# A change to a kernel

A Trainium2 kernel in raw Bass. Each change is traced through the code before it is run; then its result is given, and at the end why.

## The inputs

From the reference program:

~~~python
D_MODEL = 1024
BATCH = 1
SEQ = 512
DEPTH = 2
GRID_W = 64
CHUNK = 128
Q_BLOCK = 128
D_A = D_MODEL // 2
H_A = 8
HD_A = D_A // H_A
D_B = D_MODEL // 2
HEAD_DIM = 64
H_B = D_B // HEAD_DIM
KV_HEADS = 2
Q_PER_KV = H_B // KV_HEADS
D_KV = KV_HEADS * HEAD_DIM
ROPE_AXIS_DIM = HEAD_DIM // 2
ROPE_THETA = 10000.0
EPS = 1e-6
SPLITS = (D_A, D_A, D_A, D_B, D_KV, D_KV, D_B)
D_IN = sum(SPLITS)
D_MIX = D_A + D_B
DEPTH_2 = 1
N_META = 16
BLOCK = 128
PAD = BLOCK - N_META
SB_HEADS = 8
SB_WIDTH = SB_HEADS * HEAD_DIM
SWA_Q_HEADS = 16
SWA_KV_HEADS = 2
SWA_GROUP = SWA_Q_HEADS // SWA_KV_HEADS
SWA_WIDTH = SWA_Q_HEADS * HEAD_DIM
SWA_KV_WIDTH = SWA_KV_HEADS * HEAD_DIM
WINDOW = 128
RMS_EPS = 1e-6
SPLITS_2 = (SB_WIDTH, SB_WIDTH, SB_WIDTH, SWA_WIDTH, SWA_KV_WIDTH, SWA_KV_WIDTH, SB_WIDTH, SWA_WIDTH, D_MODEL, D_MODEL)
IN_COLS = sum(SPLITS_2)
_drawn_inputs = setup_inputs
def setup_inputs(seed=0):
    out = dict(first_inputs(seed))
    for name, value in second_inputs(seed + 1).items():
        if name != "x":
            out[name + "_2"] = value
    return out
def setup_inputs(seed=0):
    import zlib
    import numpy as np
    out = dict(_drawn_inputs(seed))
    spreads = {}
    factors = {'ln_a_b': 3.499,
     'q_norm_g': 8.0,
     'k_norm_g': 8.0,
     'meta_tokens_2': 4.277,
     'norm_gain_2': 8.0,
     'attn_sinks_2': 8.0,
     'final_norm_gain_2': 2.711}
    for name, (base, spread) in spreads.items():
        noise = np.random.default_rng([zlib.crc32(name.encode()), seed]).standard_normal(out[name].shape)
        drawn = base * np.exp(spread * noise) if base else spread * noise
        out[name] = __import__('jax').numpy.asarray(drawn.astype(out[name].dtype))
    for name, factor in factors.items():
        out[name] = (out[name] * factor).astype(out[name].dtype)
    return out
~~~

## The kernel

This version passes the check below. Parts that the changes do not touch are left out, as marked.

~~~python
import numpy as np
import concourse.bass as bass
from concourse import mybir
from contextlib import ExitStack
F32 = mybir.dt.float32
F32R = mybir.dt.float32r
ALU = mybir.AluOpType
ACT = mybir.ActivationFunctionType
AX = mybir.AxisListType
I32 = mybir.dt.int32
P = 128
SEQ, D = 512, 1024
NT, KT = SEQ // P, D // P
# ... lines 14 to 17 left out
DEPTH = 2
# ... lines 19 to 25 left out
SLABS = len(IN_SLABS) + OUT_SLABS
UNITS_BY_SLAB = [6, 8, 12, 16, 20, 22, 24, 26, 28, 30, 31, 32, 36, 40, 47, 48]
UNITS = 48
CREDIT = 5
FIRST_UNITS = [(0, 0), (0, 1), (1, 0), (1, 1), (0, 2), (0, 3), (1, 2), (1, 3)]
TILE_UNITS = [3, 4, 7, 8]
# ... lines 32 to 37 stand in the diff
META = 16
SB_Q, SB_K, SB_V, SW_Q, SW_K, SB_Z, SW_Z, G_SB, G_SW = 0, 512, 1024, 1536, 2560, 2816, 3328, 4352, 5376
HALF_K2 = (0, 1, 9, 10, 11, 12, 33, 34, 35, 36)
SLABS2 = [("w_in_2", SB_V, 8), ("w_in_2", SB_V + 256, 8)]
SLABS2 += [("w_in_2", SB_K, 8), ("w_in_2", SB_Q, 8), ("w_in_2", SB_Z, 8)]
SLABS2 += [("w_in_2", SB_K + 256, 8), ("w_in_2", SB_Q + 256, 8), ("w_in_2", SB_Z + 256, 8)]
SLABS2 += [("w_in_2", SW_K, 8)]
SLABS2 += [("w_in_2", SW_Q + 256 * i, 8) for i in range(4)] + [("w_in_2", SW_Z + 256 * i, 8) for i in range(4)]
SLABS2 += [("w_in_2", G_SB, 8), ("w_in_2", G_SW, 8), ("w_in_2", G_SB + 256, 8)]
SLABS2 += [("w_branch_sb_2", 0, 4), ("w_branch_swa_2", 0, 8)]
for i in range(1, 4):
    SLABS2 += [("w_in_2", G_SB + 256 * i, 8)] * (i > 1)
    SLABS2 += [("w_in_2", G_SW + 256 * i, 8), ("w_branch_sb_2", 256 * i, 4), ("w_branch_swa_2", 256 * i, 8)]
SLABS2 += [("w_out_2", 256 * i, 8) for i in range(4)]
# ... lines 52 to 55 left out
QK_SLAB = [3, 2, 3, 2, 6, 5, 6, 5]
QK_BANK = [4, 5, 6, 7, 5, 1, 5, 1]
GATE_UNIT = [16, 17, 23, 24]
# ... lines 59 to 65 stand in the diff
GATE_ENDS = [2, 5, 8, 11, 14]
GATE_SLAB_HI, GATE_SLAB_LOW = [3, 4, 6, 7], [4, 5, 7, 8]
BRANCH_HI, BRANCH_LOW = [9, 10], [12, 13]
Z_AT = [0, 512, 1024, 896]
# ... lines 70 to 77 left out
def build(nc, a, out):
    with ExitStack() as ctx:
        names = {}
        def sem(name):
            names[name] = ctx.enter_context(nc.semaphore(name))
            return names[name]
        at = [(nc.sbuf_base + 63) // 64 * 64]
        def sb(name, shape, dt=F32, offset=None):
            size = 4 * int(np.prod(shape[1:]))
            size = (size + 31) // 32 * 32
            if offset is None:
                offset = at[0]
                at[0] += size
                assert at[0] <= nc.sbuf_usable_end, (name, at[0], nc.sbuf_usable_end)
            t = nc.alloc_sbuf_tensor_at(name, shape, dt, offset=offset)
            return t
        def pad():
            at[0] += (origin - at[0]) % 512
        def region(size):
            at[0] += size
            assert at[0] <= nc.sbuf_usable_end, (at[0], nc.sbuf_usable_end)
            return at[0] - size
        KB = 1024
        ident = sb("ident", [P, P])
        origin = at[0]
# ... lines 103 to 111 stand in the diff
        fold = sb("fold", [P, 64])
        pad()
        row_gain = sb("row_gain", [P, D])
        r_gain = at[0]
        qk_gain = sb("qk_gain", [P, 2, HD])
        at[0] = r_gain + 2048
        r_sbias = at[0]
        sbias = sb("sbias", [P, 4, P])
        r_rope = at[0]
        rope = sb("rope", [P, 2, NT, HD])
        small = sb("small", [P, 256])
        base2 = at[0]
        r_y = region(16 * KB)
# ... lines 125 to 144 left out
        t1 = sb("t1", [P, SEQ], F32, r_z)
        t2 = sb("t2", [P, SEQ], F32, r_z + 2 * KB)
# ... lines 147 to 156 left out
        at[0] = base2
        r_ysb = at[0]
        ysb = sb("ysb", [P, 2, 4, SEQ], F32R)
        consts_r = sb("consts_r", [P, CONSTS - 8], F32R)
        small2 = sb("small2", [P, 256], F32, r_gain)
        rope_m = sb("rope_m", [META, 2, HD], F32, r_gain + KB)
        sink = sb("sink", [P, 16], F32, r_gain + 3 * KB // 2)
        sb_start = at[0]
# ... lines 165 to 177 left out
        sp_ = sb("sp", [P, 2, Z_ALL])
# ... lines 179 to 182 left out
        at[0] = sb_start
# ... lines 184 to 195 left out
        tok_start = at[0]
        tokw = sb("tokw", [P, NT, 1280])
        at[0] = tok_start
        pw = sb("pw", [P, 4, 2, 256])
        pwt = sb("pwt", [P, 2, 2, SEQ], F32R)
        assert at[0] <= tok_start + 20 * KB
        tz = sb("tz", [P, 2, SEQ], F32, tok_start + 20 * KB)
        tg = sb("tg", [P, 4, SEQ])
# ... lines 204 to 214 stand in the diff
            return tz[:, c % 2, :]
        def stick_bank(h, b):
            return 4 * (h % 2) + b
# ... lines 218 to 246 left out
        def wide(ap):
            return ap.rearrange("p (k a) n -> p k (a n)", a=2)
# ... lines 249 to 265 left out
        ps = ctx.enter_context(nc.psum_tensor("ps", [P, 8, SEQ], F32))
        O_BANK, T_BANK, F_BANK = 3, 4, 6
        x_loaded = [sem(f"x_loaded{t}") for t in range(NT)]
# ... lines 269 to 273 left out
        w_loaded = [sem(f"w_loaded{i}") for i in range(RING)]
# ... lines 275 to 277 left out
        whi_done = sem("whi_done")
        slab_split = sem("slab_split")
        unit_done = sem("unit_done")
# ... lines 281 to 306 left out
        ga_tanh = sem("ga_tanh")
        gb_tanh = sem("gb_tanh")
        gate_ready = sem("gate_ready")
# ... lines 310 to 323 stand in the diff
        hm_ready = sem("hm_ready")
        sv_hi, sv_lo = sem("sv_hi"), sem("sv_lo")
        z_tanh, gate_done = sem("z_tanh"), sem("gate_done")
# ... lines 327 to 333 left out
        w_lo = sem("w_lo")
        sbo_done, sbo_copied, sbo_read = sem("sbo_done"), sem("sbo_copied"), sem("sbo_read")
        ysb_ready = sem("ysb_ready")
        meta_sq, meta_step, meta_root = sem("meta_sq"), sem("meta_step"), sem("meta_root")
        km_masked, kt_done, km_hi, km_lo = sem("km_masked"), sem("kt_done"), sem("km_hi"), sem("km_lo")
# ... lines 339 to 346 stand in the diff
        tokm_copied = sem("tokm_copied")
        gate_slab_hi, branch_hi = sem("gate_slab_hi"), sem("branch_hi")
        rope2_done = sem("rope2_done")
# ... lines 350 to 358 left out
        g_tanh = sem("g_tanh")
        merged = sem("merged")
        sum_ready = sem("sum_ready")
        fin_sq, last_sum, last_ready = sem("fin_sq"), sem("last_sum"), sem("last_ready")
        last_gained = sem("last_gained")
        fin_ready = sem("fin_ready")
        block = ctx.enter_context(nc.Block())
        @block.sync
        def _(sp):
            sp.dma_start(x[:, 0, 0:512], a["x"][0, 0:P, 0:512]).then_inc(x_loaded[0], 16)
            sp.dma_start(ident[:], a["ident"]).then_inc(const_loaded, 16)
            with sp.Fori(0, DEPTH) as l:
# ... lines 371 to 375 left out
                def w_in_slab(i):
                    col, w = IN_SLABS[i]
                    if i in HALF_K:
                        at_ = (col // 512 * 512 + (col // 256 % 2) * (4 * P * DIN1)) - D * DIN1
                        return bass.AP(a["w_in"].tensor, next_w_in + at_, [[DIN1, P], [P * DIN1, 4], [1, 512]])
                    return bass.AP(a["w_in"].tensor, next_w_in + (col - D * DIN1), [[DIN1, P], [P * DIN1, KT], [1, w]])
                def w_out_slab(i):
                    at_ = 512 * (i // 2) + (i % 2) * (4 * P * D) - D * D
                    return bass.AP(a["w_out"].tensor, next_w_out + at_, [[D, P], [P * D, 4], [1, 512]])
                def slab(i):
                    n = i - len(IN_SLABS)
                    w = 256 if n >= 0 else IN_SLABS[i][1]
                    src = w_out_slab(n) if n >= 0 else w_in_slab(i)
                    sp.wait_ge(slab_split, l * SLABS + i + 1)
                    sp.sem_inc(slab_asked, 1)
                    whole = n >= 0 or i in HALF_K
                    if i == 0:
                        for piece, loaded in enumerate((first_loaded, w_loaded[0])):
                            at_ = bass.AP(src.tensor, src.offset + 2 * piece * P * DIN1,
# ... lines 395 to 403 left out
                sp.wait_ge(tlo_done, l * 39)
# ... lines 405 to 407 left out
                sp.wait_ge(x_back, l * 4 + 4)
                sp.wait_ge(whi_done, l * SLABS + 2)
                g = lambda dst, src, **kw: sp.dma_start(dst, src, **kw).then_inc(gain_loaded, 16)
# ... lines 411 to 419 left out
                sp.wait_ge(vn_ready, l * 4 + 4)
                sp.dma_start(row_gain[:], rows_to_all(a["post_g"], row_at, D)).then_inc(post_loaded, 16)
                sp.wait_ge(xs_ready, l * 4 + 4)
                sp.dma_start(norm_gain[:], rows_to_all(a["norm_gains"], next_row_at, D)).then_inc(norm_loaded, 16)
                for i in range(9, SLABS):
                    slab(i)
            def slab2(j):
                name, col, n = SLABS2[j]
                src = a[name][0].rearrange("(k p) n -> p k n", p=P)
                dst = raw[j % RING][:, 0:n, :]
                if j in HALF_K2:
                    at_, k0 = col // 512 * 512, 4 * (col // 256 % 2)
                    src, dst = src[:, k0:k0 + 4, at_:at_ + 512], wide(raw[j % RING])
                else:
                    src = src[:, :, col:col + 256]
                sp.wait_ge(slab_split, DEPTH * SLABS + j + 1)
                if j == 0:
                    sp.dma_start(dst[:, 0:2, :], src[:, 0:2, :]).then_inc(first_loaded, 16)
                    sp.dma_start(dst[:, 2:4, :], src[:, 2:4, :]).then_inc(w_loaded[0], 16)
                else:
                    sp.dma_start(dst, src).then_inc(w_loaded[j % RING], 16)
            slab2(0)
            slab2(1)
            late = lambda dst, src, **kw: sp.dma_start(dst, src, **kw).then_inc(late_loaded, 16)
            sp.wait_ge(pv_done, 8 * DEPTH)
            late(pre_gain[:], bass.AP(a["norm_gains"].tensor, DEPTH * D, [[1, P], [P, KT]]),
                 allow_slow_non_contiguous=True)
            late(consts_f[:], a["consts"])
            sp.dma_start(meta_row[:], a["meta_tokens_2"]).then_inc(meta_loaded, 16)
            for c in range(2):
                late(rope[:, c, :, :], a["rope2"][c, META:, :].rearrange("(t p) d -> p t d", p=P))
            late(rope_m[:], a["rope2"][:, 0:META, :].rearrange("c p d -> p c d"))
# ... lines 452 to 464 stand in the diff
            pool.sem_inc(slab_split, RING)
            pool.memset(eps_tile, EPS).then_inc(pool_const, 1)
# ... lines 467 to 482 left out
            with pool.Fori(0, DEPTH) as l:
# ... lines 484 to 494 left out
                for t in range(NT):
                    v = vn_buffer(t)
                    pool.wait_ge(vn_scaled, l * 4 + t + 1)
                    pool.tensor_tensor(v, v, row_gain[:, 0:512], ALU.mult).then_inc(pch, 1)
# ... lines 499 to 542 left out
            pool.wait_ge(slab_split, DEPTH * SLABS + RING + 9)
# ... lines 544 to 546 left out
            for j in range(10, 18):
                if j in (13, 14):
                    continue
                if j == 15:
                    pool.wait_ge(slab_split, DEPTH * SLABS + RING + j)
# ... lines 552 to 557 left out
            def window_out_lo(w):
# ... lines 559 to 561 left out
                pool.tensor_tensor(qw[:, 4 * u + 1:4 * u + 4:2, q], yw[:, w % 2], qw[:, 4 * u:4 * u + 4:2, q].bitcast(F32),
                                   ALU.subtract).then_inc(ysw_ready, 1)
            def part_low(j, n, parts, hi_part):
                s, k = j % RING, slice(2 * n, 2 * n + 2)
                pool.wait_ge(hi_part, n + 1)
                ins = pool.tensor_tensor(wlo[s][:, k, :], raw[s][:, k, :], whi[s][:, k, :].bitcast(F32), ALU.subtract)
                if n == parts - 1:
                    ins.then_inc(slab_split, 1)
            pool.wait_ge(slab_split, DEPTH * SLABS + RING + 19)
            for w in range(16):
                nk = P + (META if w < 4 else P)
                pool.wait_ge(inv_ready, w + 1)
                for i in (2 * w, 2 * w + 1):
                    at_ = 128 + 4 * (i % 4)
                    pool.tensor_tensor(pw[:, i % 4, :, 0:nk], pw[:, i % 4, :, 0:nk],
                                       insert_dim(small2[:, at_:at_ + 2], 2, nk), ALU.mult).then_inc(pw_ready, 1)
# ... lines 578 to 581 left out
                if w in GATE_SLAB_LOW:
                    part_low(19, GATE_SLAB_LOW.index(w), 4, gate_slab_hi)
                if w in BRANCH_LOW:
                    part_low(20, BRANCH_LOW.index(w), 2, branch_hi)
            for w in (14, 15):
# ... lines 587 to 594 stand in the diff
                split2_lo(j)
            for t in range(NT):
                if t == 3:
                    pool.wait_ge(fin_sq, 4)
                    first = small2[:, 16:17]
                    pool.tensor_tensor(first, first, eps_tile[:, 0:1], ALU.add).then_inc(last_sum, 1)
                    pool.wait_ge(last_sum, 1)
                pool.wait_ge(fin_sq, t + 1 + t // 3)
                m = small2[:, 8 + t:9 + t]
                pool.tensor_tensor(m, m, small2[:, 16:17] if t == 3 else eps_tile[:, 0:1], ALU.add)\
                    .then_inc(pool_step, 1)
                pool.wait_ge(pool_step, 4 + 15 * DEPTH + t + 1)
                pool.tensor_tensor(small2[:, 12 + t:13 + t], m, minus_half[:, 0:1], ALU.pow).then_inc(fin_root, 1)
        N_DCH = a["N_DCH"]
        @block.scalar
        def _(act):
            act.dma_start(x[:, 0, 512:], a["x"][0, 0:P, 512:]).then_inc(x_loaded[0], 16)
            act.dma_start(norm_gain[:], rows_to_all(a["norm_gains"], 0, D)).then_inc(norm_loaded, 16)
            def split_hi(l, i):
# ... lines 614 to 616 left out
                act.wait_ge(w_loaded[s], l * (8 * SLABS) + 16 * (i // RING) + 16)
                before = UNITS_BY_SLAB[n - RING] + UNITS * (i // SLABS - (n < RING))
                act.wait_ge(unit_done, l * UNITS + before + CREDIT)
                if n == len(IN_SLABS):
                    act.activation(whi[s][:, 0:4, :], raw[s][:, 0:4, :], ACT.Copy).then_inc(mix_slab_hi, 1)
                    act.activation(whi[s][:, 4:8, :], raw[s][:, 4:8, :], ACT.Copy).then_inc(whi_done, 1)
                    return
                act.activation(whi[s][:, :, 0:w], raw[s][:, :, 0:w], ACT.Copy).then_inc(whi_done, 1)
            def first_slab_hi(l, i, piece):
                if piece == 0:
                    act.wait_ge(first_loaded, l * 16 + 16 * (i // SLABS) + 16)
                    act.wait_ge(unit_done, l * UNITS + UNITS_BY_SLAB[SLABS - RING] + UNITS * (i // SLABS - 1) + CREDIT)
                else:
                    act.wait_ge(w_loaded[0], l * (8 * SLABS) + 16 * (i // RING) + 16)
                k = slice(4 * piece, 4 * piece + 4)
                act.activation(whi[0][:, k, :], raw[0][:, k, :], ACT.Copy).then_inc(whi_done if piece else first_hi, 1)
# ... lines 633 to 817 left out
            base = DEPTH * UNITS + CREDIT
            def link(ins, n=1):
                sent[0] += n
                ins.then_inc(ach, 1)
                act.wait_ge(ach, sent[0])
            def split2(j):
                s, n = j % RING, SLABS2[j][2]
                act.wait_ge(w_loaded[s], 16 * (DEPTH * SLABS // RING + j // RING + 1))
                act.wait_ge(unit_done, base + (UNITS_BY_SLAB2[j - 2] if j >= 2 else (UNITS_BY_SLAB[14] - UNITS, 0)[j]))
                act.activation(whi[s][:, 0:n, :], raw[s][:, 0:n, :], ACT.Copy).then_inc(whi_done, 1)
            def unit(n):
                act.wait_ge(unit_done, base + n)
# ... lines 830 to 999 left out
            def part_hi(j, n, parts, hi_part):
                s, k = j % RING, slice(2 * n, 2 * n + 2)
                if n == 0:
                    act.wait_ge(w_loaded[s], 16 * (DEPTH * SLABS // RING + j // RING + 1))
                    act.wait_ge(unit_done, base + UNITS_BY_SLAB2[j - 2])
                ins = act.activation(whi[s][:, k, :], raw[s][:, k, :], ACT.Copy)
                ins.then_inc(hi_part, 1)
                if n == parts - 1:
                    act.wait_ge(hi_part, parts)
                    act.sem_inc(whi_done, 1)
# ... lines 1010 to 1021 left out
            for w in range(17):
# ... lines 1023 to 1036 left out
                if w in GATE_ENDS:
                    merge_tanh(1 + GATE_ENDS.index(w))
# ... lines 1039 to 1042 left out
            split2(22)
            split2(23)
            for g in range(1, 4):
                j = 17 + 4 * g
                for k in range(2) if g > 1 else (1,):
                    for c in (2 * g, 2 * g + 1):
                        unit(53 + 8 * g + 2 * k + c % 2 + 1)
                        act.wait_ge(merged, c - 1)
                        act.activation(gate_tile(c, k), ps[:, 4 + 2 * k + c % 2, :], ACT.Tanh, scale=0.5)\
# ... lines 1052 to 1075 stand in the diff
                link(dve.tensor_copy(hi, src))
                return dve.tensor_tensor(lo, src, hi.bitcast(F32), ALU.subtract)
            def normalise(l, ahead, t):
                dve.wait_ge(norm_loaded, l * 16 + ahead * 16 + 16)
                dve.wait_ge(norm_root, l * 4 + ahead * 4 + t + 1)
                dve.scalar_tensor_tensor(xs[:, t, :], x[:, t, :], norm_rs[:, t:t + 1], norm_gain[:], ALU.mult,
                                         ALU.mult).then_inc(xs_ready, 1)
            def first_slab_low(l, i, piece):
                if piece == 0:
                    dve.wait_ge(first_hi, l + i // SLABS + 1)
                else:
                    dve.wait_ge(whi_done, l * SLABS + i + 1)
                    dve.wait_ge(slab_split, l * SLABS + RING + i)
                k = slice(4 * piece, 4 * piece + 4)
                dve.tensor_tensor(wlo[0][:, k, :], raw[0][:, k, :], whi[0][:, k, :].bitcast(F32),
                                  ALU.subtract).then_inc(slab_split if piece else first_low, 1)
            def transposed_x(l, ahead, t, halves=(0, 1)):
                for half in halves:
                    dve.wait_ge(h_hi, l * 8 + ahead * 8 + 2 * t + half + 1)
                    k, n = slice(4 * half, 4 * half + 4), slice(t * P, t * P + P)
                    dve.tensor_tensor(hlo[:, k, n], ps[:, 2 * t + half, :].rearrange("p (k n) -> p k n", k=4),
                                      hhi[:, k, n].bitcast(F32), ALU.subtract).then_inc(h_ready, 1)
            def slab_low(l, i):
                s = i % RING
                w = IN_SLABS[i % SLABS][1] if i % SLABS < len(IN_SLABS) else 256
                dve.wait_ge(whi_done, l * SLABS + i + 1)
                dve.wait_ge(slab_split, l * SLABS + RING + i)
                dve.tensor_tensor(wlo[s][:, :, 0:w], raw[s][:, :, 0:w], whi[s][:, :, 0:w].bitcast(F32),
                                  ALU.subtract).then_inc(slab_split, 1)
            FIRST = 0
            dve.sem_inc(x_back, 4)
# ... lines 1107 to 1117 left out
            for l in range(DEPTH):
                transposed_x(l, 0, 3)
                count = [FIRST]
                def link(ins):
                    count[0] += 1
                    ins.then_inc(dch, 1)
                    dve.wait_ge(dch, l * N_DCH + count[0])
# ... lines 1125 to 1376 left out
            base = DEPTH * UNITS + CREDIT
            count = [FIRST]
            def link(ins):
                count[0] += 1
                ins.then_inc(dch, 1)
                dve.wait_ge(dch, l * N_DCH + count[0])
            def split(hi, lo, src):
                return parts(link, hi, lo, src)
            def low(lo, src, hi, scale=None):
                if scale is None:
                    return dve.tensor_tensor(lo, src, hi.bitcast(F32), ALU.subtract)
                return dve.scalar_tensor_tensor(lo, src, scale, hi.bitcast(F32), ALU.mult, ALU.subtract)
# ... lines 1389 to 1446 left out
            def slab2_low(j):
                dve.wait_ge(whi_done, DEPTH * SLABS + j + 1)
                dve.wait_ge(slab_split, DEPTH * SLABS + RING + j)
                low(wlo[j % RING][:], raw[j % RING][:], whi[j % RING][:]).then_inc(slab_split, 1)
# ... lines 1451 to 1591 left out
            def transposed_lo(w):
                for kb in range(2):
                    dve.wait_ge(tw_hi, 10 + 2 * w + kb + 1)
                    low(pwt[:, 1, kb, :], ps[:, 4 + kb, :], pwt[:, 0, kb, :]).then_inc(tw_lo, 1)
# ... lines 1596 to 1629 left out
            for w in range(18):
                if w < 16:
                    window_norm(w)
                if w == 0:
                    slab2_low(18)
# ... lines 1635 to 1637 left out
                    transposed_lo(w - 1)
                if w == 15:
                    slab2_low(21)
# ... lines 1641 to 1682 stand in the diff
                for k in range(n):
                    pe.matmul(out_ap, lhsT=lhi(k), rhs=rhi(k), start=first and k == 0, stop=False, skip_group_check=True)
                    pe.matmul(out_ap, lhsT=lhi(k), rhs=rlo(k), start=False, stop=False, skip_group_check=True)
                    m = pe.matmul(out_ap, lhsT=llo(k), rhs=rhi(k), start=False, stop=last and k == n - 1,
                                  skip_group_check=True)
                return m
# ... lines 1689 to 1696 left out
            pe.sem_inc(unit_done, CREDIT)
# ... lines 1698 to 1706 left out
            with pe.Fori(0, DEPTH) as l:
                def slab_here(i):
                    pe.wait_ge(slab_split, l * SLABS + RING + i + 1)
                def by_token(i, t, out_ap):
                    s, w = i % RING, IN_SLABS[i][1]
                    product(out_ap, lambda k: hhi[:, k, t * P:t * P + P], lambda k: hlo[:, k, t * P:t * P + P],
                            lambda k: whi[s][:, k, 0:w], lambda k: wlo[s][:, k, 0:w], KT).then_inc(unit_done, 1)
                def by_token_half(i, half, t, turned_between=None):
                    s = i % RING
                    hi, lo = wide(whi[s]), wide(wlo[s])
                    m = None
                    for at_ in (0, 2):
                        if at_ and turned_between is not None:
                            x_transposed(l, 0, turned_between)
                        if (i, t) == (0, 0):
                            pe.wait_ge(*((slab_split, l * SLABS + RING + 1) if at_ else (first_low, l + 1)))
# ... lines 1723 to 1726 left out
                    m.then_inc(unit_done, 1)
# ... lines 1728 to 1856 left out
                for i, t, piece in halves_of_two + [(i, t, None) for i, t in whole]:
# ... lines 1858 to 1872 left out
                    tt = slice(t * P, t * P + P)
                    o = ps[:, 2 * t + i // 2, :]
                    hi, lo = wide(whi[i % RING]), wide(wlo[i % RING])
# ... lines 1876 to 1883 left out
            def slab2_here(j):
                pe.wait_ge(slab_split, DEPTH * SLABS + RING + j + 1)
            def tokens(j, t, out_ap):
                s, tt = j % RING, slice(t * P, t * P + P)
                product(out_ap, lambda k: hhi[:, k, tt], lambda k: hlo[:, k, tt],
                        lambda k: whi[s][:, k, :], lambda k: wlo[s][:, k, :], KT).then_inc(unit_done, 1)
            def tokens_half(j, half, t, turned_between=None):
                s, tt = j % RING, slice(t * P, t * P + P)
                hi, lo = wide(whi[s]), wide(wlo[s])
# ... lines 1893 to 1969 left out
            def z_cols(h, j, frm):
                at_ = Z_AT[j] % SEQ
# ... lines 1972 to 2185 left out
            for w in range(17):
# ... lines 2187 to 2191 left out
                elif w >= 15:
# ... lines 2193 to 2195 left out
                    stick_branch(20, w - 15).then_inc(unit_done, 1)
# ... lines 2197 to 2205 left out
            for part in range(2):
                for e in range(2):
# ... lines 2208 to 2214 left out
                    if part:
                        m.then_inc(unit_done, 1)
            for g in range(1, 4):
                for k in range(1 if g == 1 else 0, 4):
                    j = 17 + 4 * g + k
                    slab2_here(j)
                    for e in range(2):
                        c = 2 * g + e
                        if k >= 2:
                            pe.wait_ge(merged, c - 1)
                        elif g == 1:
                            pe.wait_ge(*((g_tanh, 6) if e else (swo_read, 16)))
                        elif (g, k) == (2, 0):
                            pe.wait_ge(tw_lo, 42)
                        else:
                            pe.wait_ge(g_tanh, 4 * (g - 1) + 2 * k + e + 1)
                        if k < 2:
                            m = columns(j, e, ps[:, 4 + 2 * k + e, :])
                        elif k == 2:
                            m = stick_branch(j, e)
# ... lines 2235 to 2255 stand in the diff
    row = np.repeat(np.arange(rows, dtype=np.float32), 64)
    col = np.tile(np.arange(64, dtype=np.float32), rows)
    tab = np.zeros((2, SEQ, HD), np.float32)
    for ax, pos in enumerate((row, col)):
# ... lines 2260 to 2305 left out
~~~

## The check

Each version is built for the chip and then run in the instruction-level simulator with its race detector on. The run must end, and the outputs must be finite and agree with the reference within bounds. A version can fail by a data race, a semaphore race, a deadlock, NaN or inf, wrong values, a read of memory that it has not written, or a refusal by the build. The simulator fills memory that was never written with NaN and refuses most reads of bytes that still belong to an earlier tile.

## Change 1, to the kernel above

~~~diff
--- before.py
+++ after.py
@@ -32,6 +32,11 @@
 TILE_AT = {3: 2}
 LAST_TILE_AT = 4
 LAST_UNITS = [(2, 0), (2, 1), (3, 0), (3, 1), (2, 2), (3, 2), (2, 3), (3, 3)]
+OUT_PRODUCTS = ["p1", "p2", "p5", "p6", "p7", "p3", "p4"]
+OUT_MADE = {"s01": 1, "t1": 2, "t3": 3, "s23": 4, "t2": 5, "t4": 6}
+OUT_HI = {"t1": 1, "s1": 2, "t3": 3, "s2": 4, "t2": 5, "s3": 6, "s4": 7, "b22": 8, "t4": 9}
+OUT_LO = {"t1": 1, "s1": 2, "t2": 3, "s2": 4, "s3": 5, "t3": 6, "s4": 7, "b22": 8, "t4": 9}
+OUT_READ = {"p1": 2, "p6": 4, "p5": 6, "p7": 8}
 OUT_UNITS = [3, 4, 6, 8]
 RING = 2
 DIN2 = 6400
@@ -59,7 +64,7 @@
 GATE_BANK = [4, 5, 1, 5]
 SUM_BANK, META_BANK = 3, 7
 UNITS_BY_SLAB2 = [7, 10, 13, 15, 17, 21, 22, 24, 29, 33, 37, 41, 45] + [47 + 2 * i for i in range(20)] + \
-                 [89, 93, 100, 101]
+                 [87, 89]
 DVE_SLABS = [21, 24, 28, 32]
 TURNS_AT = [(), (0,), (1, 2), (3, 4), (5, 6), (7, 8), (9,), ()]
 GATE_STEPS = [2, 5, 8, 10, 13, 16, 18, 21, 24, 26, 29, 32, 34, 36, 40]
@@ -103,9 +108,17 @@
         x = sb("x", [P, NT, D])
         raw = [sb(f"raw{i}", [P, KT, 256]) for i in range(RING)]
         whi = [sb(f"whi{i}", [P, KT, 256], F32R) for i in range(RING)]
+        r_w0 = at[0] - 16 * KB * RING
         wlo = [sb(f"wlo{i}", [P, KT, 256], F32R) for i in range(RING)]
+        r_h = at[0]
         hhi = sb("hhi", [P, KT, SEQ], F32R)
         hlo = sb("hlo", [P, KT, SEQ], F32R)
+        b12 = sb("b12", [P, 4, SEQ], F32, r_h)
+        b22 = sb("b22", [P, 4, SEQ], F32, r_h + 8 * KB)
+        b21_parts = sb("b21_parts", [P, 2, 4, SEQ], F32R, r_h + 16 * KB)
+        b22_parts = sb("b22_parts", [P, 2, 4, SEQ], F32R, r_h + 16 * KB)
+        s1_parts = sb("s1_parts", [P, 2, 4, 256], F32R, r_w0)
+        s2_parts = sb("s2_parts", [P, 2, 4, 256], F32R, r_w0 + 8 * KB * RING)
         pre_gain = sb("pre_gain", [P, KT])
         rows_of = sb("rows_of", [P, 8])
         rows_of_four = sb("rows_of_four", [P, 4])
@@ -204,11 +217,20 @@
         tg_next = sb("tg_next", [P, 2, SEQ])
         at[0] = sb_start + 32 * KB
         mg = sb("mg", [P, 2, KT, SEQ], F32R)
-        mgf = sb("mgf", [P, SEQ])
+        mgf = sb("mgf", [P, SEQ], F32, at[0])
+        mgf8 = sb("mgf8", [P, KT, SEQ])
+        t1_parts = sb("t1_parts", [P, 2, 4, SEQ], F32R, r_ysb)
+        t4_parts = sb("t4_parts", [P, 2, 4, SEQ], F32R, r_ysb)
+        t3_parts = sb("t3_parts", [P, 2, 4, SEQ], F32R, sb_start)
+        s4_parts = sb("s4_parts", [P, 2, 4, 256], F32R, sb_start + 16 * KB)
+        t2f = sb("t2f", [P, 4, SEQ], F32, sb_start + 24 * KB)
         at[0] = sb_start + 32 * KB
         consts_f = sb("consts_f", [P, CONSTS])
         meta_row = sb("meta_row", [META, D])
         junk2 = tg[:].rearrange("p a n -> p (a n)")[:, 0:D]
+        ROWS = (slice(0, 256), slice(256, 512))
+        def out_unit(product, m=1):
+            return 85 + 2 * OUT_PRODUCTS.index(product) + m + 1
         def gate_tile(c, k):
             return tg_next[:, c % 2, :] if (c // 2, k) == (1, 0) else tg[:, 2 * (c % 2) + k, :]
         def tgz(c):
@@ -310,14 +332,12 @@
         ug_done = sem("ug_done")
         ya_ready = sem("ya_ready")
         yb_ready = sem("yb_ready")
-        sqp_done = sem("sqp_done")
         o_scaled = sem("o_scaled")
         dch = sem("dch")
         ach = sem("ach")
         pch = sem("pch")
         out_done = sem("out_done")
         late_loaded = sem("late_loaded")
-        final_loaded = sem("final_loaded")
         meta_loaded = sem("meta_loaded")
         start_done, consts_ready = sem("start_done"), sem("consts_ready")
         mt_done = sem("mt_done")
@@ -339,8 +359,10 @@
         ln_meta, sp_meta, sprm_hi, sprm_lo = sem("ln_meta"), sem("sp_meta"), sem("sprm_hi"), sem("sprm_lo")
         z_first, terms_read = sem("z_first"), sem("terms_read")
         meta_summed, meta_z, meta_exp = sem("meta_summed"), sem("meta_z"), sem("meta_exp")
+        b12_loaded, b22_loaded = x_loaded[2:4]
+        out_made, out_hi = sem("out_made"), sem("out_hi")
+        out_lo, out_read = sem("out_lo"), sem("out_read")
         wrm_hi, wrm_lo, metao_done = sem("wrm_hi"), sem("wrm_lo"), sem("metao_done")
-        ymain_done = sem("ymain_done")
         tokw_copied = sem("tokw_copied")
         vw_hi, vw_lo, vw_clear = sem("vw_hi"), sem("vw_lo"), sem("vw_clear")
         km_clear, fold_ready = sem("km_clear"), sem("fold_ready")
@@ -452,13 +474,18 @@
             late(sink[:], rows_to_all(a["attn_sinks_2"], 0, 16))
             sp.wait_ge(x_back, 4 * DEPTH + 4)
             late(row_gain[:], rows_to_all(a["final_norm_gain_2"], 0, D))
-            for j in range(2, len(SLABS2)):
+            for j in range(2, 34):
                 slab2(j)
+            second = a["w_out_2"][0].rearrange("(k p) n -> p k n", p=P)[:, :, 512:1024]
+            sp.wait_ge(unit_done, DEPTH * UNITS + CREDIT + 81)
+            sp.dma_start(b12[:], second[:, 0:4, :]).then_inc(b12_loaded, 16)
+            slab2(34)
+            sp.dma_start(b22[:], second[:, 4:8, :]).then_inc(b22_loaded, 16)
             for t in range(3):
                 sp.wait_ge(fin_ready, t + 1)
                 sp.dma_start(out[0, t * P:t * P + P, :], x[:, t, :]).then_inc(out_done, 16)
             sp.wait_ge(fin_ready, 4)
-            sp.dma_start(out[0, 3 * P:, 0:512], x[:, 3, 0:512]).then_inc(out_done, 16)
+            sp.dma_start(out[0, 3 * P:, 512:], x[:, 3, 512:]).then_inc(out_done, 16)
             sp.wait_ge(out_done, 16 * 5)
         @block.gpsimd
         def _(pool):
@@ -587,8 +614,8 @@
                 window_gated(w)
                 window_out_lo(w - 1)
             window_out_lo(15)
-            for j in range(22, len(SLABS2)):
-                if j in DVE_SLABS or j == 36:
+            for j in range(22, 33):
+                if j in DVE_SLABS:
                     continue
                 if j - 1 in DVE_SLABS:
                     pool.wait_ge(slab_split, DEPTH * SLABS + RING + j)
@@ -1052,24 +1079,46 @@
                             .then_inc(g_tanh, 1)
                     split2(j + 2 + k)
                 split2(j + 4)
-                split2(j + 5)
-            split2(35)
-            split2(36)
+                if g < 3:
+                    split2(j + 5)
+            def b_hi(dst, src, made, free):
+                act.wait_ge(out_made, made)
+                unit(free)
+                act.activation(dst, src, ACT.Copy).then_inc(out_hi, 1)
+            def s_hi(dst, c, rows, free):
+                act.wait_ge(out_made, OUT_MADE["s23"])
+                if free:
+                    unit(free)
+                act.activation(dst, mgf8[:, c:c + 4, ROWS[rows]], ACT.Copy, scale=0.5).then_inc(out_hi, 1)
+            act.wait_ge(w_loaded[0], 16 * (DEPTH * SLABS // RING + 34 // RING + 1))
+            unit(81)
+            act.activation(b21_parts[:, 0], wide(raw[0]), ACT.Copy).then_inc(whi_done, 1)
+            b_hi(t1_parts[:, 0], wide(raw[1]), OUT_MADE["t1"], 83)
+            s_hi(s1_parts[:, 0], 4, 1, 85)
+            b_hi(t3_parts[:, 0], b12[:], OUT_MADE["t3"], 85)
+            s_hi(s2_parts[:, 0], 0, 0, 85)
+            b_hi(wide(whi[1]), t2f[:], OUT_MADE["t2"], out_unit("p1"))
+            s_hi(mg[:, 0, 0:4, ROWS[1]], 0, 1, 0)
+            s_hi(s4_parts[:, 0], 4, 0, 85)
+            act.wait_ge(b22_loaded, 32)
+            b_hi(b22_parts[:, 0], b22[:], OUT_MADE["t2"], out_unit("p2"))
+            b_hi(t4_parts[:, 0], wide(raw[0]), OUT_MADE["t4"], out_unit("p5"))
             for t in range(3):
                 act.wait_ge(sum_ready, t + 1)
                 act.activation(junk2, x[:, t, :], ACT.Square, scale=ROOT, accum_out=small2[:, 8 + t:9 + t])\
                     .then_inc(fin_sq, 1)
                 act.wait_ge(fin_sq, t + 1)
-            for half, at_ in ((0, 16), (1, 11)):
-                act.wait_ge(sum_ready, 4 + half)
+            for n, at_ in enumerate((16, 11)):
+                half = 1 - n
+                act.wait_ge(sum_ready, 4 + n)
                 act.activation(junk2[:, 0:512], x[:, 3, 512 * half:512 * half + 512], ACT.Square, scale=ROOT,
                                accum_out=small2[:, at_:at_ + 1]).then_inc(fin_sq, 1)
-                act.wait_ge(fin_sq, 4 + half)
+                act.wait_ge(fin_sq, 4 + n)
             act.wait_ge(last_gained, 2)
             act.wait_ge(fin_root, 4)
-            act.activation(x[:, 3, 512:], tg[:, 2, :], ACT.Copy, scale=small2[:, 15:16]).then_inc(last_ready, 1)
+            act.activation(x[:, 3, 0:512], tg[:, 2, :], ACT.Copy, scale=small2[:, 15:16]).then_inc(last_ready, 1)
             act.wait_ge(last_ready, 1)
-            act.dma_start(out[0, 3 * P:, 512:], x[:, 3, 512:]).then_inc(out_done, 16)
+            act.dma_start(out[0, 3 * P:, 0:512], x[:, 3, 0:512]).then_inc(out_done, 16)
         @block.vector
         def _(dve):
             def parts(link, hi, lo, src):
@@ -1641,42 +1690,113 @@
                 if w < 14:
                     window_max(w + 2)
                     window_bias(w + 2)
+            def merge_product(g, c, k):
+                dve.wait_ge(unit_done, base + 53 + 8 * g + (4 if g else 6) + 2 * k + c % 2 + 1)
+                t = gate_tile(c, k)
+                link(dve.scalar_tensor_tensor(t, t, 1.0, ps[:, 2 * k + c % 2, :], ALU.add, ALU.mult))
+            def merge_sum(c):
+                rows = slice(0, SEQ) if c >= 4 else ROWS[0]
+                link(dve.tensor_tensor(mgf8[:, c, :], gate_tile(c, 0), gate_tile(c, 1), ALU.add))
+                link(dve.tensor_scalar(mg[:, 0, c, rows], mgf8[:, c, rows], 0.5, None, ALU.mult))
+                low(mg[:, 1, c, rows], mgf8[:, c, rows], mg[:, 0, c, rows], 0.5).then_inc(merged, 1)
+                dve.wait_ge(merged, c + 1)
+            def token_sums(c):
+                a11, a21 = (mgf8[:, c:c + 2, rows] for rows in ROWS)
+                a12, a22 = (mgf8[:, c + 4:c + 6, rows] for rows in ROWS)
+                link(dve.tensor_tensor(a22, a21, a22, ALU.add))
+                link(dve.tensor_tensor(a21, a11, a21, ALU.subtract))
+                link(dve.tensor_tensor(a11, a22, a11, ALU.subtract))
+                dve.tensor_tensor(a12, a12, a11, ALU.subtract).then_inc(out_made, 1)
+            def out_slab_low(j, lo, hi):
+                dve.wait_ge(whi_done, DEPTH * SLABS + j + 1)
+                dve.wait_ge(slab_split, DEPTH * SLABS + RING + j)
+                low(lo, wide(raw[j % RING]), hi).then_inc(slab_split, 1)
             for g in range(4):
                 if g:
                     slab2_low(DVE_SLABS[g])
                 for c in (2 * g, 2 * g + 1):
                     dve.wait_ge(g_tanh, 4 * g + 2 + c % 2 + 1)
-                    for k in range(2):
-                        dve.wait_ge(unit_done, base + 53 + 8 * g + (4 if g else 6) + 2 * k + c % 2 + 1)
-                        t = gate_tile(c, k)
-                        link(dve.scalar_tensor_tensor(t, t, 1.0, ps[:, 2 * k + c % 2, :], ALU.add, ALU.mult))
-                    link(dve.tensor_tensor(mgf[:, :], gate_tile(c, 0), gate_tile(c, 1), ALU.add))
-                    link(dve.tensor_scalar(mg[:, 0, c, :], mgf[:, :], 0.5, None, ALU.mult))
-                    low(mg[:, 1, c, :], mgf[:, :], mg[:, 0, c, :], 0.5).then_inc(merged, 1)
-                    dve.wait_ge(merged, c + 1)
-            slab2_low(36)
+                    merge_product(g, c, 0)
+                    if c == 6:
+                        out_slab_low(33, wide(wlo[1]), wide(whi[1]))
+                        dve.wait_ge(b12_loaded, 32)
+                        dve.wait_ge(slab_split, DEPTH * SLABS + RING + 34)
+                        dve.tensor_tensor(wide(raw[1]), b12[:], wide(raw[1]), ALU.subtract).then_inc(out_made, 1)
+                        out_slab_low(34, b21_parts[:, 1], b21_parts[:, 0])
+                        dve.wait_ge(out_hi, OUT_HI["t1"])
+                        dve.wait_ge(out_made, OUT_MADE["t1"])
+                        low(t1_parts[:, 1], wide(raw[1]), t1_parts[:, 0]).then_inc(out_lo, 1)
+                    merge_product(g, c, 1)
+                    merge_sum(c)
+                    if c == 5:
+                        token_sums(0)
+                    if c == 6:
+                        dve.wait_ge(b22_loaded, 32)
+                        dve.tensor_tensor(b12[:], b22[:], b12[:], ALU.subtract).then_inc(out_made, 1)
+            token_sums(2)
+            dve.wait_ge(out_made, OUT_MADE["s23"])
+            def s_low(dst, c, rows, hi, name):
+                dve.wait_ge(out_hi, OUT_HI[name])
+                low(dst, mgf8[:, c:c + 4, ROWS[rows]], hi, 0.5).then_inc(out_lo, 1)
+            def add_out(t, half, bank, product, m):
+                dve.wait_ge(unit_done, base + out_unit(product, m))
+                v = x[:, t, 512 * half:512 * half + 512]
+                return dve.tensor_tensor(v, v, ps[:, bank, :], ALU.add)
             def final_norm(t):
                 dve.wait_ge(fin_root, t + 1)
                 dve.scalar_tensor_tensor(x[:, t, :], x[:, t, :], small2[:, 12 + t:13 + t], row_gain[:], ALU.mult,
                                          ALU.mult).then_inc(fin_ready, 1)
             def last_half(half):
-                v, o = x[:, 3, 512 * half:512 * half + 512], (mgf[:, :], tg[:, 2, :])[half]
-                dve.tensor_tensor(v, v, ps[:, 6 + half, :], ALU.add).then_inc(sum_ready, 1)
-                dve.wait_ge(sum_ready, 4 + half)
+                n = 1 - half
+                v, o = x[:, 3, 512 * half:512 * half + 512], (mgf[:, :], tg[:, 2, :])[n]
+                dve.wait_ge(sum_ready, 4 + n)
                 dve.tensor_tensor(o, v, row_gain[:, 512 * half:512 * half + 512], ALU.mult).then_inc(last_gained, 1)
-            for t in range(3):
-                dve.wait_ge(unit_done, base + 93 + OUT_UNITS[t])
-                v = x[:, t, :].rearrange("p (b n) -> p b n", b=2)
-                dve.tensor_tensor(v, v, ps[:, 2 * t:2 * t + 2, :], ALU.add).then_inc(sum_ready, 1)
-                if t in (1, 2):
-                    final_norm(t - 1)
+            s_low(s1_parts[:, 1], 4, 1, s1_parts[:, 0], "s1")
+            for m in range(2):
+                add_out(m, 0, 4 + m, "p1", m).then_inc(out_read, 1)
+            dve.wait_ge(out_made, OUT_MADE["t1"])
+            dve.wait_ge(unit_done, base + 85)
+            dve.tensor_tensor(t2f[:], b22[:], wide(raw[1]), ALU.subtract).then_inc(out_made, 1)
+            dve.wait_ge(out_made, OUT_MADE["t2"])
+            dve.wait_ge(out_hi, OUT_HI["t2"])
+            low(wide(wlo[1]), t2f[:], wide(whi[1])).then_inc(out_lo, 1)
+            s_low(s2_parts[:, 1], 0, 0, s2_parts[:, 0], "s2")
+            s_low(mg[:, 1, 0:4, ROWS[1]], 0, 1, mg[:, 0, 0:4, ROWS[1]], "s3")
+            dve.wait_ge(out_made, OUT_MADE["t3"])
+            dve.wait_ge(out_hi, OUT_HI["t3"])
+            low(t3_parts[:, 1], b12[:], t3_parts[:, 0]).then_inc(out_lo, 1)
+            dve.wait_ge(slab_split, DEPTH * SLABS + RING + 35)
+            dve.tensor_tensor(wide(raw[0]), wide(raw[0]), t2f[:], ALU.subtract).then_inc(out_made, 1)
+            add_out(0, 1, 4, "p6", 0).then_inc(out_read, 1)
+            s_low(s4_parts[:, 1], 4, 0, s4_parts[:, 0], "s4")
+            add_out(1, 1, 5, "p6", 1).then_inc(out_read, 1)
+            dve.wait_ge(out_hi, OUT_HI["b22"])
+            low(b22_parts[:, 1], b22[:], b22_parts[:, 0]).then_inc(out_lo, 1)
+            for m in range(2):
+                add_out(2 + m, 1, 2 + m, "p5", m).then_inc(out_read, 1)
+            add_out(2, 1, 4, "p7", 0).then_inc(out_read, 1)
+            dve.wait_ge(out_made, OUT_MADE["t4"])
+            dve.wait_ge(out_hi, OUT_HI["t4"])
+            low(t4_parts[:, 1], wide(raw[0]), t4_parts[:, 0]).then_inc(out_lo, 1)
+            dve.wait_ge(out_read, OUT_READ["p5"])
+            add_out(3, 1, 5, "p7", 1).then_inc(out_read, 1)
+            dve.wait_ge(out_read, OUT_READ["p1"])
+            for m in range(2):
+                link(add_out(m, 0, 6 + m, "p2", m))
+            dve.wait_ge(out_read, OUT_READ["p6"])
+            for m in range(2):
+                add_out(m, 1, 2 + m, "p3", m).then_inc(sum_ready, 1)
+            final_norm(0)
+            add_out(2, 0, 4, "p4", 0).then_inc(sum_ready, 1)
+            final_norm(1)
+            dve.sem_inc(sum_ready, 1)
+            last_half(1)
+            final_norm(2)
+            add_out(3, 0, 5, "p4", 1).then_inc(sum_ready, 1)
             last_half(0)
-            final_norm(2)
-            dve.wait_ge(unit_done, base + 93 + OUT_UNITS[3])
-            last_half(1)
             dve.wait_ge(last_gained, 2)
             dve.wait_ge(fin_root, 4)
-            dve.tensor_scalar(x[:, 3, 0:512], mgf[:, :], small2[:, 15:16], None, ALU.mult).then_inc(fin_ready, 1)
+            dve.tensor_scalar(x[:, 3, 512:], mgf[:, :], small2[:, 15:16], None, ALU.mult).then_inc(fin_ready, 1)
         @block.tensor
         def _(pe):
             def product(out_ap, lhi, llo, rhi, rlo, n, first=True, last=True):
@@ -2235,21 +2355,47 @@
                         else:
                             m = columns(j, e, ps[:, 2 + e, :], lambda k: qw[:, 2 * k, :], lambda k: qw[:, 2 * k + 1, :])
                         m.then_inc(unit_done, 1)
-            for i, t in [(i, t) for i in range(2) for t in range(NT)] + LAST_UNITS:
-                if t == 0:
-                    slab2_here(33 + i)
-                tt = slice(t * P, t * P + P)
-                o = ps[:, 2 * t + i // 2, :]
-                hi, lo = wide(whi[(33 + i) % RING]), wide(wlo[(33 + i) % RING])
-                if (i, t) == (0, 0):
-                    pe.wait_ge(merged, 7)
-                for n in range(4):
-                    c = 4 * (i % 2) + n
-                    if t == 0 and i == 1 and n == 3:
-                        pe.wait_ge(merged, 8)
-                    m = product(o, lambda _: mg[:, 0, c, tt], lambda _: mg[:, 1, c, tt], lambda _: hi[:, n, :],
-                                lambda _: lo[:, n, :], 1, first=c == 0, last=c == KT - 1)
-                m.then_inc(unit_done, 1)
+            def out_product(bank, m, tokens_of, w_hi, w_lo, first):
+                at_ = slice(P * m, P * m + P)
+                hi, lo = tokens_of
+                return product(ps[:, bank + m, :], lambda k: hi[:, k, at_], lambda k: lo[:, k, at_],
+                               lambda k: w_hi[:, k, :], lambda k: w_lo[:, k, :], 4, first=first)
+            def merged_part(c, rows):
+                return mg[:, 0, c:c + 4, ROWS[rows]], mg[:, 1, c:c + 4, ROWS[rows]]
+            def parts_of(ap):
+                return ap[:, 0], ap[:, 1]
+            slab2_here(33)
+            pe.wait_ge(g_tanh, 16)
+            pe.wait_ge(merged, 4)
+            for m in range(2):
+                out_product(4, m, merged_part(0, 0), wide(whi[1]), wide(wlo[1]), True).then_inc(unit_done, 1)
+            slab2_here(34)
+            pe.wait_ge(merged, 8)
+            for m in range(2):
+                out_product(6, m, merged_part(4, 0), *parts_of(b21_parts), True).then_inc(unit_done, 1)
+            pe.wait_ge(out_lo, OUT_LO["t1"])
+            pe.wait_ge(out_lo, OUT_LO["s1"])
+            for m in range(2):
+                out_product(2, m, parts_of(s1_parts), *parts_of(t1_parts), True).then_inc(unit_done, 1)
+            pe.wait_ge(out_lo, OUT_LO["t2"])
+            pe.wait_ge(out_lo, OUT_LO["s2"])
+            for m in range(2):
+                pe.wait_ge(out_read, OUT_READ["p1"] - 1 + m)
+                out_product(4, m, parts_of(s2_parts), wide(whi[1]), wide(wlo[1]), False).then_inc(unit_done, 1)
+            pe.wait_ge(out_lo, OUT_LO["s3"])
+            pe.wait_ge(out_lo, OUT_LO["t3"])
+            for m in range(2):
+                pe.wait_ge(out_read, OUT_READ["p6"] - 1 + m)
+                out_product(4, m, merged_part(0, 1), *parts_of(t3_parts), False).then_inc(unit_done, 1)
+            pe.wait_ge(out_lo, OUT_LO["s4"])
+            pe.wait_ge(out_lo, OUT_LO["b22"])
+            for m in range(2):
+                pe.wait_ge(out_read, OUT_READ["p5"] - 1 + m)
+                out_product(2, m, parts_of(s4_parts), *parts_of(b22_parts), False).then_inc(unit_done, 1)
+            pe.wait_ge(out_lo, OUT_LO["t4"])
+            for m in range(2):
+                pe.wait_ge(out_read, OUT_READ["p7"] - 1 + m)
+                out_product(4, m, merged_part(4, 1), *parts_of(t4_parts), False).then_inc(unit_done, 1)
 def axial_tables():
     rows, f = SEQ // 64, 16
     inv = (np.float32(10000.0) ** (-np.arange(0, 32, 2, dtype=np.float32) / np.float32(32))).astype(np.float32)
~~~

### Trace

1. Hunks, in order.
 - Constants: `OUT_PRODUCTS`, `OUT_MADE`, `OUT_HI`, `OUT_LO` and `OUT_READ` are added. The `UNITS_BY_SLAB2` tail becomes `[87, 89]`.
 - SBUF: `r_w0` and `r_h` are added. `b12`, `b22`, `b21_parts`, `b22_parts`, `s1_parts` and `s2_parts` alias older buffers.
 - Second SBUF hunk: `mgf` aliases the new `mgf8`. `t1_parts`, `t4_parts`, `t3_parts`, `s4_parts` and `t2f` alias the `r_ysb` and `sb_start` areas. `out_unit` is added.
 - Semaphores: three are dropped. `out_made`, `out_hi`, `out_lo` and `out_read` are added, and `b12_loaded`, `b22_loaded` reuse `x_loaded[2:4]`.
 - Sync: slabs 2 to 33, then `b12`, slab 34, `b22`. The last-row halves are swapped.
 - Pool: its last loop of lows now runs over slabs 22 to 32, less those in `DVE_SLABS`.
 - Scalar: the last splits become `b_hi`/`s_hi`.
 - Vector: the merge is split up, with sums, lows and output additions.
 - Tensor: eight half-depth groups become seven block products in banks 2 to 7.

2. Algebra. Does the scheme give M·W? `token_sums` runs in place: a22 = A21+A22 (S1), a21 = A11−A21 (S3), a11 = S1−A11 (S2), a12 = A12−S2 (S4). Weights: T1 = b12−raw[1], T3 = b22−b12, T2 = b22−T1, and raw[0]−t2f = B21−T2 = −T4. Banks 4/5 collect p1, +p6, +p7, +p4. Banks 2/3 collect p5, +p3, and banks 6/7 hold p2. Additions: C11 = p1+p2; C12 = (p1+p6)+(p5+p3); C22 = p5+(p1+p6+p7); C21 = p1+p6+p7 plus the sign-flipped p4. The scheme is right, provided raw[0] still holds B21 when T4 is formed.

3. Counters. `out_made` goes 1 at c=5, 2 (t1) and 3 (t3) at c=6, 4 from `token_sums(2)`, then t2 = 5 and t4 = 6, matching `OUT_MADE`. Scalar order t1, s1, t3, s2, t2, s3, s4, b22, t4 matches `OUT_HI`. Vector lows t1, s1, t2, s2, s3, t3, s4, b22, t4 match `OUT_LO`. `out_read`: p1 gives 1, 2; p6 gives 3, 4; p5 gives 5, 6; p7 gives 7, 8. These agree.

4. Units. For g=3, k=0,1 give 78 to 81 and k=2,3 give 82 to 85. `out_unit("p1", 0)` = 86, p1 ends at 87, p2 at 89, p5 at 91, p6 at 93, p7 at 95, p3 at 97, p4 at 99. The tensor queue issues in that order. `split2(33)` reads `UNITS_BY_SLAB2[31]` = 47+36 = 83, the end of slab 31, the slot's former owner. Fine.

5. Deadlock? P6 wants `out_lo` 4 and `out_read` 1+m; both are issued on Vector before its wait for unit 92. P7 wants `out_lo` 6 and `out_read` 3, 4. `add_out(0, 1, 4, "p6", 0)` needs only 92, so P7's m=0 can proceed. b22's hi waits for unit 89, and t4's hi for unit 91. P3 waits for `out_read` 5, 6, P4 for 7, 8, all reachable. No cycle appears among the printed lines.

6. PSUM reuse. P5 with `start` lands in banks 2/3, last read by `merge_product` for c=6,7 with k=1; `pe.wait_ge(merged, 8)` follows those reads. P1 and P2 land on tanh banks 4 to 7, covered by `pe.wait_ge(g_tanh, 16)`. P6, P7, P4 and P3 each wait for the preceding reader through `out_read`. The Trainium skill says two engines in one bank and quadrant collide, and these waits keep them apart.

7. Aliases on hhi/hlo. `b12` is 4·512·4 = 8 KiB at `r_h`, `b22` the next 8 KiB, and `b21_parts` is 16 KiB at `r_h + 16 * KB`, which is hlo. The `b12` DMA waits for unit 81, the last `columns` reading hhi by default; k=3 passes qw instead. `b22_parts` over `b21_parts` waits for `out_unit("p2")`. `t4_parts` over `t1_parts` waits for p5. These close.

8. Where do `s1_parts` and `s2_parts` sit? `raw` is two buffers of [P, 8, 256]: 4·8·256 = 8192 bytes each. `whi` is two more of 8192. The list comprehensions allocate raw[0], raw[1], whi[0], whi[1] in succession. `r_w0 = at[0] - 16 * KB * RING` is taken after `whi` and before `wlo`, so it goes back 32 KiB: exactly 16 of `whi` plus 16 of `raw`. Hence `r_w0` is the start of raw[0]. `s1_parts` is 2·4·256·4 = 8192 bytes and covers all of raw[0]; `s2_parts` at +16 KiB covers whi[0].

9. Is raw[0] free then? Slab 34 is even, so raw[0] holds B21. Its readers are `b21_parts[:, 0]` on Scalar, `out_slab_low(34, b21_parts[:, 1], ...)` on Vector, and T4: `dve.tensor_tensor(wide(raw[0]), wide(raw[0]), t2f[:], ALU.subtract)`. `s_hi(s1_parts[:, 0], 4, 1, 85)` waits for `out_made` 4 and unit 85. The first two reads precede that, but the T4 read does not: Vector issues it after t3's low, having waited for `out_hi` 5, 6 and 3, all at least the s1 count or later in program order. So T4 reads S1's hi and low parts instead of B21. The product p4 is then wrong whatever the timing.

10. What orders the T4 write against P5's reads? P5 reads `parts_of(s1_parts)`, the same 8 KiB, and finishes at units 90, 91. Before the T4 write, Vector's waits on the tensor engine are units 86, 87 (p1) and 85. Through Scalar it gets `out_hi` up to 6: t2 waited on `out_unit("p1")` = 87, and s2 and t3 on 85. Scalar's p2 wait (b22) comes after, at `out_hi` 8, and its p5 wait after that, at 9. The wait on `slab_split` `RING + 35` is met by Vector's own low of slab 34. No line carries unit 91 to Vector before it overwrites raw[0]. P5 reading `s1_parts` and Vector writing raw[0] are therefore unordered.

11. Could the whi[0] alias also break? `s2_parts` is written after unit 85, when slab 32's products are done, and slab 34 no longer uses whi[0]. That one holds. t2's hi in whi[1] waits for p1, the last reader of slab 33 there; its low in wlo[1] follows `out_hi` 5. S3 goes to `mg[:, :, 0:4, ROWS[1]]`, which no earlier product reads. The new Scalar copies and Vector subtractions have SBUF operands and F32 or F32R outputs, nothing illegal. The contents of the `sb_start` area and the total space rest on lines left out.

12. Forecast. Two faults come from one address: `s1_parts` lies on raw[0]. T4's input is destroyed on every schedule. Vector's in-place T4 write and P5's matmul reads of the same bytes have no ordering path. With the race detector on, that unordered pair should be met first, during the run.

Verdict before the run: it fails with a data race (chance of passing: 4 in 100).

### Result

The version failed with a data race.

~~~text
RaceCondition: Single-core race (core 0)
WRITE(raw0_51) without proper synchronization with prior op READ(s1_parts_63) which is PE instruction #4772, but this WRITE is only synchronized with PE instructions through #4746.
Prior Instruction I-9038 :  PE Matmult out=[dt.float32@ps_set+1024:[[4096, 128], [1, 512]]] in=[dt.float32r@t1_parts_141_set+2048:[[4096, 128], [1, 512]], dt.float32r@s1_parts_63_set:[[2048, 128], [1, 128]]] start_tensor_calc=False stop_tensor_calc=False tile_size=(128, 128) tile_position=(0, 0) 
Current Instruction I-4529 : DVE TensorTensor wait:S[slab_split]>=69 out=[dt.float32@raw0_51_set:[[2048, 128], [1, 2048]]] in=[dt.float32@raw0_51_set:[[2048, 128], [1, 2048]], dt.float32@t2f_145_set:[[2048, 128], [1, 2048]]] op=AluOpType.subtract  update:S[out_made]++1
~~~

## Trying a fix

Step 10 found this: I-4529 is Vector's in-place T4 subtraction on `raw0_51`, and I-9038 is P5's matmul reading `s1_parts_63` there, PE instruction 4772, while Vector's order reaches only 4746. Moving `r_w0` to `whi[0]` separates them and keeps B21.

~~~diff
--- before.py
+++ after.py
@@ -109,5 +109,5 @@
         raw = [sb(f"raw{i}", [P, KT, 256]) for i in range(RING)]
         whi = [sb(f"whi{i}", [P, KT, 256], F32R) for i in range(RING)]
-        r_w0 = at[0] - 16 * KB * RING
+        r_w0 = at[0] - 8 * KB * RING
         wlo = [sb(f"wlo{i}", [P, KT, 256], F32R) for i in range(RING)]
         r_h = at[0]
~~~

Going back 16 KiB puts `s1_parts` on whi[0] and `s2_parts` on wlo[0]. Slab 32 last uses both, its products end at unit 85, and both Scalar copies wait for that; slab 34 writes its parts to `b21_parts`. No space is added, and raw[0] keeps B21. A remaining risk is `dve.sem_inc(sum_ready, 1)`, which no wait orders after the third counted increment, besides aliases resting on lines left out. A pass is likelier than not. Chance of passing: 80 in 100.

The patched version failed with a data race.

~~~text
RaceCondition: Single-core race (core 0)
READ(x_50) without proper synchronization with prior op WRITE(x_50) which is DVE instruction #966, but this READ is only synchronized with DVE instructions through #962.
Prior Instruction I-4539 : DVE TensorTensor wait:S[unit_done]>=191 out=[dt.float32@x_50_set+2560:[[4096, 128], [1, 512]]] in=[dt.float32@x_50_set+2560:[[4096, 128], [1, 512]], dt.float32@ps_set+1024:[[4096, 128], [1, 512]]] op=AluOpType.add  update:S[out_read]++1
Current Instruction I-4543 : DVE TensorTensor wait:S[unit_done]>=195 out=[dt.float32@x_50_set+2560:[[4096, 128], [1, 512]]] in=[dt.float32@x_50_set+2560:[[4096, 128], [1, 512]], dt.float32@ps_set+2048:[[4096, 128], [1, 512]]] op=AluOpType.add  update:S[out_read]++1
~~~

### A second try, on top of the first

The first fault is gone: the message no longer names raw[0]. Another race that it hid now shows. I-4539 waits for 191 = 101 + 90 and writes `x` from element 2560 = 2·1024 + 512; it is `add_out(2, 1, 2, "p5", 0)`. I-4543 waits for 195 = 101 + 94; it is `add_out(2, 1, 4, "p7", 0)` and reads those elements back. The earlier write is DVE instruction 966, and the read is synchronized through 962. Change 1 put `dve.wait_ge(out_read, OUT_READ["p5"])` between the two P7 additions, so it guards only row tile 3. It belongs before both; count 6 is already issued there. A like slip follows: nothing makes Vector wait for its third `sum_ready` increment before `dve.sem_inc(sum_ready, 1)`, which could stand in for it. A wait for 3 supplies that order.

~~~diff
--- before.py
+++ after.py
@@ -1775,9 +1775,9 @@
             for m in range(2):
                 add_out(2 + m, 1, 2 + m, "p5", m).then_inc(out_read, 1)
+            dve.wait_ge(out_read, OUT_READ["p5"])
             add_out(2, 1, 4, "p7", 0).then_inc(out_read, 1)
             dve.wait_ge(out_made, OUT_MADE["t4"])
             dve.wait_ge(out_hi, OUT_HI["t4"])
             low(t4_parts[:, 1], wide(raw[0]), t4_parts[:, 0]).then_inc(out_lo, 1)
-            dve.wait_ge(out_read, OUT_READ["p5"])
             add_out(3, 1, 5, "p7", 1).then_inc(out_read, 1)
             dve.wait_ge(out_read, OUT_READ["p1"])
@@ -1790,4 +1790,5 @@
             add_out(2, 0, 4, "p4", 0).then_inc(sum_ready, 1)
             final_norm(1)
+            dve.wait_ge(sum_ready, 3)
             dve.sem_inc(sum_ready, 1)
             last_half(1)
~~~

Both P5 additions are issued before the moved wait, so it cannot deadlock, and it covers both P7 additions. The wait for `sum_ready` 3 needs only the two P3 additions and the first P4 addition, all earlier in Vector's queue. No count changes. The other repeated additions to `x` follow waits for `out_read` 2 and 4, the `dch` link or `fin_root`. What remains is aliasing in lines left out and the output values, so a pass is likely. Chance of passing: 84 in 100.

The patched version passed the check.

The pass confirms that both reported races are gone; the patched version was not run on a chip. This cures both. The moved wait asks for count 6, where 5 would cover row tile 2. The try named `fin_root` among the waits that cover the other repeated additions, but none of them rests on it: the p2 additions follow the wait for `out_read` 2, and the p3 additions follow the wait for 4 and the `dch` link. By the code the wait for `sum_ready` 3 closes a real gap, but the run before it reported nothing there and no run tested it alone, so it is not proven.

## Why change 1 failed

The first rule comes from the message and the code: a write needs an ordering path after an earlier read of the same bytes on another engine. Before the change no matmul operand in the printed lines lay on raw[0], so Vector's reads of it met no tensor-engine access.

The second rule holds within the Vector engine: an instruction that reads what an earlier one wrote needs an explicit drain, or a wait that is met only after that write, on its own increment or on one ordered after it. The Trainium skill's page "VectorE: DVE Perf Modes" says that the drain between Vector operations does not make such a read safe. It also reports that one Vector operation in between removed the stale read it measured; here the second P5 addition lies between, so the run does not show that a chip would read `x` stale. Before the change each part of `x` got one output addition, and its next reader waited for `sum_ready` or `fin_root`; the block products add twice to six of the eight half rows of tiles, and once to the first halves of row tiles 2 and 3.

For raw[0] a chip would be harmed: by the code, the subtraction reads S1's parts in place of B21 on every schedule, and it may overwrite S1 under p5. The Trainium skill's overview says engines run in parallel and synchronise only by semaphores.

The trace in hindsight. Steps 8 to 10 decided the first result, and they hold: the 32 KiB step back to raw[0], then the missing path from unit 91 to Vector.

One count in step 1 is wrong, without effect on the verdict: the old output loop ran sixteen half-depth units, eight plus the eight of `LAST_UNITS`, in eight full-depth groups, not eight half-depth groups.

The trace did not look for Vector's repeated additions to the same part of `x`. Step 3 matched the `out_read` counts, and step 6 used them for the tensor engine's waits, but neither asked whether Vector itself waits between two additions. The run after the first patch showed the gap.

Step 9's second fault, T4 formed from S1 instead of B21, was not run to its output; the patched version lacks it, since its `s1_parts` lies off raw[0]. Step 11 left the `sb_start` contents and the space total to left-out lines, and step 7's hhi readers rest partly on left-out lines; the patched version met no refusal there.

To carry over. When a change lays new buffers over old ones by subtracting from a running offset, add up in bytes what lies between, name the buffer hit, and look for its later readers and in-place writers with no wait on the new buffer's readers. When it adds to the same bytes several times on the Vector engine, look between each addition and the next for an explicit drain or a wait that is met only after the earlier one has written.
